# A change to a kernel

A Trainium2 kernel in raw Bass. Each change is traced through the code before it is run; then its result is given, and at the end why.

## The inputs

From the reference program:

~~~python
D_MODEL = 2048
BATCH = 1
SEQ = 256
DEPTH = 2
N_A_LAYERS = DEPTH // 2
N_B_LAYERS = DEPTH - N_A_LAYERS
SSM_EXPAND = 2
D_INNER = SSM_EXPAND * D_MODEL
SSM_HEADDIM = 64
N_SSM_HEADS = D_INNER // SSM_HEADDIM
N_SSM_GROUPS = 8
HEADS_PER_GROUP = N_SSM_HEADS // N_SSM_GROUPS
D_STATE = 128
CONV_W = 4
SSD_CHUNK = 128
GN = N_SSM_GROUPS * D_STATE
CONV_DIM = D_INNER + 2 * GN
D_IN_PROJ = D_INNER + CONV_DIM + N_SSM_HEADS
HEAD_DIM = 64
N_Q_HEADS = D_MODEL // HEAD_DIM
N_KV_HEADS = 8
Q_PER_KV = N_Q_HEADS // N_KV_HEADS
WINDOW = 128
KV_WIDTH = N_KV_HEADS * HEAD_DIM
ROPE_THETA = 10000.0
ATTN_SCALE = 1.0 / math.sqrt(HEAD_DIM)
D_FF = 4 * D_MODEL
DEEPNORM_ALPHA = (2.0 * DEPTH) ** 0.25
DEEPNORM_BETA = (8.0 * DEPTH) ** -0.25
LN_EPS = 1e-5
RMS_EPS = 1e-5
kernel_name = 'yoco_ssd_swa_sink_hybrid'
_drawn_inputs = setup_inputs
def setup_inputs(seed: int = 0) -> dict:
    key = jax.random.key(seed)
    ks = jax.random.split(key, 20)
    f32 = jnp.float32
    nrm = lambda k, shape, scale: jax.random.normal(k, shape, f32) * scale
    x = jax.random.normal(ks[0], (BATCH, SEQ, D_MODEL), f32)
    a_w_in = nrm(ks[1], (N_A_LAYERS, D_MODEL, D_IN_PROJ), D_MODEL ** -0.5)
    a_conv_w = nrm(ks[2], (N_A_LAYERS, CONV_W, CONV_DIM), CONV_W ** -0.5)
    a_conv_b = nrm(ks[3], (N_A_LAYERS, CONV_DIM), 0.02)
    dt0 = jnp.exp(jax.random.uniform(ks[4], (N_A_LAYERS, N_SSM_HEADS), f32,
                                     math.log(1e-3), math.log(1e-1)))
    a_dt_bias = dt0 + jnp.log(-jnp.expm1(-dt0))
    a_A_log = jnp.log(jax.random.uniform(ks[5], (N_A_LAYERS, N_SSM_HEADS), f32, 1.0, 16.0))
    a_D = 1.0 + nrm(ks[6], (N_A_LAYERS, N_SSM_HEADS), 0.1)
    a_norm_w = 1.0 + nrm(ks[7], (N_A_LAYERS, D_INNER), 0.02)
    a_w_out = nrm(ks[8], (N_A_LAYERS, D_INNER, D_MODEL), DEEPNORM_BETA * D_INNER ** -0.5)
    kv_w = jnp.concatenate([
        nrm(ks[9], (D_MODEL, KV_WIDTH), D_MODEL ** -0.5),
        nrm(ks[10], (D_MODEL, KV_WIDTH), DEEPNORM_BETA * D_MODEL ** -0.5)], axis=1)
    b_w_q = nrm(ks[11], (N_B_LAYERS, D_MODEL, N_Q_HEADS * HEAD_DIM), D_MODEL ** -0.5)
    b_sinks = nrm(ks[12], (N_B_LAYERS, N_Q_HEADS), 0.5)
    b_w_o = nrm(ks[13], (N_B_LAYERS, N_Q_HEADS * HEAD_DIM, D_MODEL),
                DEEPNORM_BETA * (N_Q_HEADS * HEAD_DIM) ** -0.5)
    mlp_w1 = nrm(ks[14], (DEPTH, D_MODEL, D_FF), DEEPNORM_BETA * D_MODEL ** -0.5)
    mlp_w2 = nrm(ks[15], (DEPTH, D_FF, D_MODEL), DEEPNORM_BETA * D_FF ** -0.5)
    ln_g = 1.0 + nrm(ks[16], (DEPTH, 2, D_MODEL), 0.02)
    ln_b = nrm(ks[17], (DEPTH, 2, D_MODEL), 0.02)
    return {'x': x, 'a_w_in': a_w_in, 'a_conv_w': a_conv_w, 'a_conv_b': a_conv_b,
            'a_dt_bias': a_dt_bias, 'a_A_log': a_A_log, 'a_D': a_D, 'a_norm_w': a_norm_w,
            'a_w_out': a_w_out, 'kv_w': kv_w, 'b_w_q': b_w_q, 'b_sinks': b_sinks,
            'b_w_o': b_w_o, 'mlp_w1': mlp_w1, 'mlp_w2': mlp_w2, 'ln_g': ln_g, 'ln_b': ln_b}
def setup_inputs(seed=0):
    import zlib
    import numpy as np
    out = dict(_drawn_inputs(seed))
    spreads = {}
    factors = {'a_conv_b': 6.149, 'a_norm_w': 23.728, 'b_sinks': 29.712}
    for name, (base, spread) in spreads.items():
        noise = np.random.default_rng([zlib.crc32(name.encode()), seed]).standard_normal(out[name].shape)
        drawn = base * np.exp(spread * noise) if base else spread * noise
        out[name] = __import__('jax').numpy.asarray(drawn.astype(out[name].dtype))
    for name, factor in factors.items():
        out[name] = (out[name] * factor).astype(out[name].dtype)
    return out
~~~

## The kernel

This version passes the check below. Parts that the changes do not touch are left out, as marked.

~~~python
from collections import defaultdict
from contextlib import contextmanager
import numpy as np
import concourse.bass as bass
from concourse import mybir
F32 = mybir.dt.float32
F32R = mybir.dt.float32r
ACT = mybir.ActivationFunctionType
ALU = mybir.AluOpType
AX = mybir.AxisListType
P = 128
T = 256
NH = T // P
D = 2048
KT = D // P
# ... lines 16 to 18 left out
HD = 64
GW = GH * HD
DS = 128
NHD = NG * GH
# ... lines 23 to 26 left out
BLK = 512
# ... lines 28 to 33 left out
RAW = 4
# ... lines 35 to 37 left out
SLAB_CHUNKS = 32
K_ID, K_TRI, K_STRI, K_SMASK, K_AMASK, K_SEL, K_COS, K_SIN, K_END = 0, 128, 256, 384, 512, 768, 832, 896, 960
UNITS = [(b, c, j) for b in range(QB) for c in range(2) for j in range(2)]
FILLS = [("q", nb, c) for nb in (2, 3) for c in range(8)] + [
# ... lines 42 to 45 left out
OUTPUT_PIECES = [(h, slice(c, c + BLK)) for h in range(NH) for c in range(0, D, BLK)]
class Counts:
# ... lines 48 to 51 left out
    def step(self, sem):
        return 16 if sem in self.by_dma else 1
    def up(self, sem):
        self.n[sem] += 1
        return self.step(sem)
    def now(self, sem, back=0):
        return (self.base[sem] + (self.n[sem] - back)) * self.step(sem)
    def next(self, sem, k=1):
        self.n[sem] += k
# ... lines 61 to 66 stand in the diff
        per = {sem: times_of * (n - before.get(sem, 0)) for sem, n in start.items()}
        with self.eng.Fori(0, times) as i:
            for sem, k in per.items():
                if k:
                    self.base[sem] = i * k
            yield i
        for sem, n in self.n.items():
            assert n - start.get(sem, 0) == per.get(sem, 0), (sem, n - start.get(sem, 0), per.get(sem, 0))
        for sem, k in per.items():
            self.base[sem] = 0
            self.n[sem] = start[sem] + k * times
def build(nc, t, out):
    w_hi_done = nc.alloc_semaphore("w_hi_done")
    w_split = nc.alloc_semaphore("w_split")
    w_used = nc.alloc_semaphore("w_used")
    act_hi_done = nc.alloc_semaphore("act_hi_done")
    act_split = nc.alloc_semaphore("act_split")
    o_split = nc.alloc_semaphore("o_split")
    cross_out = nc.alloc_semaphore("cross_out")
    dve_step = nc.alloc_semaphore("dve_step")
# ... lines 87 to 102 left out
    rstd_ready = nc.alloc_semaphore("rstd_ready")
# ... lines 104 to 106 left out
    normed = [nc.alloc_semaphore(f"h{h}_normed") for h in range(NH)]
    dve_affine = nc.alloc_semaphore("dve_affine")
    act_affine = nc.alloc_semaphore("act_affine")
    half_done = nc.alloc_semaphore("half_done")
    centred = nc.alloc_semaphore("centred")
    res_ready = nc.alloc_semaphore("res_ready")
    f_squared = nc.alloc_semaphore("f_squared")
    k_turned = nc.alloc_semaphore("k_turned")
    q_turned = nc.alloc_semaphore("q_turned")
    maxima_ready = nc.alloc_semaphore("maxima_ready")
    exps_ready = nc.alloc_semaphore("exps_ready")
    full = [nc.alloc_semaphore(f"full{b}") for b in range(8)]
    free = [nc.alloc_semaphore(f"free{b}") for b in range(8)]
    output_ready = nc.alloc_semaphore("output_ready")
    loaded = [nc.alloc_semaphore(f"loaded{s}") for s in range(RAW)]
# ... lines 122 to 128 left out
    gains_in = nc.alloc_semaphore("gains_in")
    out_done = nc.alloc_semaphore("out_done")
    by_dma = {*loaded, *x_in, ident_in, consts_in, vectors_in, per_head_in, x_again_in, gains_in, out_done}
    at = [(nc.sbuf_base + 31) // 32 * 32]
    def place(name, shape, dt=F32, offset=None):
        size = int(np.prod(shape[1:])) * 4
        if offset is None:
            offset = at[0]
            at[0] += (size + 31) // 32 * 32
        return nc.alloc_sbuf_tensor_at(name, shape, dt, offset=offset)
# ... lines 139 to 141 left out
    actA = place("actA", [P, KT, 2, T], F32R)
    y_at = at[0]
    actB = place("actB", [P, KT, 2, T], F32R)
    yT = place("yT", [P, DI // P, T], F32, y_at)
    res_at = at[0]
    res = place("res", [P, NH, D])
# ... lines 148 to 173 left out
        def put(name, shape, dtype=F32):
            x = place(name, shape, dtype, pos[0])
            pos[0] += (int(np.prod(shape[1:])) * 4 + 31) // 32 * 32
            assert pos[0] <= limit, (name, pos[0] - limit)
            return x
        return put
    end = nc.sbuf_usable_end
    put = region(res_at, res_at + NH * D * 4)
# ... lines 182 to 185 left out
    put = region(scr, end)
# ... lines 187 to 196 left out
    put = region(y_at, y_at + KT * 2 * T * 4)
# ... lines 198 to 203 left out
    eA = put("eA", [P, NHD])
    dv = put("dv", [P, 12, NH * NHD])
    dth = place("dth", [P, 2, T], F32, y_at + 16 * 1024)
    csr = place("csr", [P, NH, NHD], F32R, y_at + 24 * 1024)
# ... lines 208 to 220 stand in the diff
    qtok = put("qtok", [P, NH, BLK])
    kz = put("kz", [P, KV, T])
    vtok = place("vtok", [P, NH, BLK], F32, sel_at)
    otok = put("otok", [P, BLK])
    put = region(scr, scr + 2 * D * 4)
# ... lines 226 to 228 left out
    ps = nc.alloc_psum_tensor("ps", [P, 8, BLK], F32)
    ss, var, rstd = small[:, 0:2], small[:, 2:4], small[:, 4:6]
    mhalf, per_gw, epsilon = [small[:, k:k + 2] for k in (8, 96, 98)]
    mvb = small[:, 10:14].rearrange("p (c k) -> p c k", c=2)
    bst = small[:, 16:64].rearrange("p (c k) -> p c k", c=2)
    mx, mm_, nm, sb_, es, rs, den, rinv = [small[:, 64 + 4 * i:68 + 4 * i] for i in range(8)]
    def column_chunk(w, r, c, n=BLK):
        rows = CH // n * P
        return w[bass.ds(r, rows), bass.ds(c, n)].rearrange("(k p) n -> p k n", p=P)
    def group_chunks(g, first=False):
        cols = [COL_B + g * DS, COL_C + g * DS] + [COL_XS + g * GW + i * P for i in range(4)]
        if first:
            cols.insert(2, COL_DT - NHD)
        for c in cols:
            for r in range(2):
                yield t["w_in"], r * CH, c, P
        for r in range(8):
            yield t["w_in"], r * 2 * P, COL_Z + g * GW, BLK
    def slab_chunks(w, row):
# ... lines 248 to 255 stand in the diff
    block = nc.Block()
    with block:
        @block.sync
        def _(e):
            C = Counts(e, by_dma)
            n = [0]
            def load(w, r, c, cols, also_next=False, wait=True):
                if wait and C.any(w_split, back=-1 if also_next else 0):
                    e.wait_ge(w_split, C.now(w_split, back=-1 if also_next else 0))
                C.n[w_split] += 1
                s = n[0] % RAW
                e.dma_start(
                    raw[:, s, :].rearrange("p (k n) -> p k n", n=cols), column_chunk(w, r, c, cols)).then_inc(
                        loaded[s], C.up(loaded[s]))
                n[0] += 1
            def load_group(g):
                for k, args in enumerate(group_chunks(g)):
                    load(*args, also_next=(k == 11), wait=(k != 12))
            def load_x(g):
                cols = slice(g * BLK, (g + 1) * BLK)
                e.dma_start(xin[:, :, cols], t["x"][0, :, cols].rearrange("(h p) n -> p h n", p=P)).then_inc(
                    x_in[g], C.up(x_in[g]))
            def load_first_group():
# ... lines 279 to 281 left out
                for k, args in enumerate(group_chunks(0, first=True)):
                    load(*args)
# ... lines 284 to 288 left out
            C.n[w_split] = 1 - RAW
            load_first_group()
            before = dict(C.n)
            load_group(1)
            with C.loop(3, before, 2) as i:
                for b in range(2):
                    load_group(2 * i + 2 + b)
            for half in range(2):
                for args in slab_chunks(t["w_out"], half * D):
# ... lines 298 to 304 stand in the diff
                        load(*args)
                for args in mlp_chunks(layer, 3):
                    load(*args)
            mlp(0)
            for w, blocks in ((t["kv_w"], 2), (t["w_q"], 2)):
                for nb in range(blocks):
                    for r in range(8):
                        load(w, r * 2 * P, nb * BLK, BLK)
            rest = [("o", nb, c) for nb in (0, 1) for c in (6, 7)] + [("o", nb, c) for nb in (2, 3) for c in range(8)]
            for kind, nb, r in FILLS + rest:
                load(t["w_q"] if kind == "q" else t["w_o"], r * 2 * P, nb * BLK, BLK)
            mlp(1)
            for h, cols in OUTPUT_PIECES:
                e.wait_ge(output_ready, C.next(output_ready))
                e.dma_start(out[0, h * P:(h + 1) * P, cols], res[:, h, cols]).then_inc(out_done, C.up(out_done))
            e.wait_ge(out_done, C.now(out_done))
        @block.tensor
        def _(e):
            C = Counts(e, by_dma)
            def emptied(b):
                if C.any(free[b]):
                    e.wait_ge(free[b], C.now(free[b]))
# ... lines 327 to 329 left out
            def chunk():
                s = C.n[w_split] % RING
                e.wait_ge(w_split, C.next(w_split))
                return s
            def row_tile(b, act, ready={}, inside={}):
                if 0 in ready:
                    e.wait_ge(act_split, C.next(act_split, ready[0]))
                fill(b)
                for h in range(2):
                    s = chunk()
                    for k in range(8):
                        kt = 8 * h + k
                        if kt and kt in ready:
                            e.wait_ge(act_split, C.next(act_split, ready[kt]))
                        if kt in inside:
                            inside[kt]()
                        w = slice(k * P, (k + 1) * P)
                        e.matmul(ps[:, b, :].rearrange("p (a n) -> p a n", a=2), whi[:, s, w], act[:, kt, :, :],
                                 start=(kt == 0), stop=False)
                        last = e.matmul(ps[:, b, T:2 * T], wlo[:, s, w], act[:, kt, 0, :],
                                        start=False, stop=(kt == KT - 1))
                    last.then_inc(w_used, C.up(w_used))
            def column_chunk_products(b0, act, c, ready=0, halfway=None):
                if ready:
                    e.wait_ge(act_split, C.next(act_split, ready))
                s = chunk()
                for k in range(2):
# ... lines 357 to 360 left out
                    for h in range(NH):
                        tk = slice(h * P, (h + 1) * P)
                        e.matmul(ps[:, b0 + h, :], act[:, kt, 0, tk], whi[:, s, w], start=(kt == 0), stop=False)
                        e.matmul(ps[:, b0 + h, :], act[:, kt, 0, tk], wlo[:, s, w], start=False, stop=False)
                        last = e.matmul(ps[:, b0 + h, :], act[:, kt, 1, tk], whi[:, s, w], start=False,
                                        stop=(kt == KT - 1))
                last.then_inc(w_used, C.up(w_used))
            def column_block(b0, act, ready=None, after=None):
                if (ready or {}).get(0, 0) == 4:
                    e.wait_ge(act_split, C.next(act_split, 4))
                    ready = {4: 4}
# ... lines 372 to 377 left out
            def column_block_by_halves(b0, act, ready=((), ()), after=((), ())):
                slots = []
                for h in range(NH):
                    fill(b0 + h)
                    tk = slice(h * P, (h + 1) * P)
                    for c in range(8):
                        if c in ready[h]:
                            e.wait_ge(act_split, C.next(act_split, ready[h][c]))
                        if h == 0:
                            slots.append(chunk())
                        for k in range(2):
                            kt = 2 * c + k
                            w = slice(k * BLK, (k + 1) * BLK)
                            hi_w, lo_w = whi[:, slots[c], w], wlo[:, slots[c], w]
                            e.matmul(ps[:, b0 + h, :], act[:, kt, 0, tk], hi_w, start=(kt == 0), stop=False)
                            e.matmul(ps[:, b0 + h, :], act[:, kt, 0, tk], lo_w, start=False, stop=False)
                            last = e.matmul(ps[:, b0 + h, :], act[:, kt, 1, tk], hi_w, start=False, stop=(kt == KT - 1))
                        if h:
                            last.then_inc(w_used, C.up(w_used))
                        elif c == 7:
                            last.then_inc(half_done, C.up(half_done))
                        if c in after[h]:
                            after[h][c]()
            def slab(act, ready=None, after=None, by_halves=None):
                for nb in range(3 if by_halves else 4):
                    column_block(2 * (nb % 2), act, ready if nb == 0 else None, after if nb == 0 else None)
                if by_halves:
                    column_block_by_halves(2, act, after=((), by_halves))
            def transposes(b, tiles, counted=True):
                fill(b, counted)
                for i, x in enumerate(tiles):
                    last = e.transpose(ps[:, b, i * P:(i + 1) * P], x, ident[:, :])
                last.then_inc(full[b], C.up(full[b]))
# ... lines 411 to 415 left out
            def vector_transposes():
                e.wait_ge(vectors_in, C.next(vectors_in, 6))
                fill(6)
                for k in range(5):
                    last = e.transpose(ps[:, 6, k * 48:(k + 1) * 48], vst[0:48, k, :], ident[0:48, 0:48])
                last = e.transpose(ps[:, 6, 240:272], nst[0:32, :], ident[0:32, 0:32])
                last.then_inc(full[6], C.up(full[6]))
                fill(7)
                for k in range(2):
                    last = e.transpose(ps[:, 7, k * 64:(k + 1) * 64], gst[0:64, k, :], ident[0:64, 0:64])
# ... lines 426 to 432 left out
            def dt_sums():
# ... lines 434 to 436 left out
                for c in range(NH):
                    last = e.matmul(ps[:, 4, c * NHD:(c + 1) * NHD], kst[:, K_TRI:K_TRI + P],
# ... lines 439 to 446 left out
            def s1(par):
# ... lines 448 to 452 left out
                for c in range(NH):
                    tk = slice(c * P, (c + 1) * P)
                    last = e.matmul(ps[:, 6, (1 + c) * P:(2 + c) * P], xT[:, par, 0, tk], xT[:, par, 1, tk],
                                    start=True, stop=True)
                last.then_inc(full[6], C.up(full[6]))
            def seg(c, hh, b):
# ... lines 459 to 462 left out
                for h in range(4):
                    last = e.matmul(ps[:, b, h * P:(h + 1) * P], sel8[:, 4 * hh + h, :], cs2[:, c, :],
# ... lines 465 to 473 left out
            def intra(c, b):
                e.wait_ge(m_ready, C.next(m_ready))
                fill(b)
                for h in range(GH):
                    last = e.matmul(ps[:, b, h * HD:(h + 1) * HD], em[:, c, h * P:(h + 1) * P],
                                    xdt[:, c, h * HD:(h + 1) * HD], start=True, stop=True)
                last.then_inc(full[b], C.up(full[b]))
# ... lines 481 to 509 left out
            def group(par, prev):
                pieces = {0: lambda: s1(prev), 1: s2, 2: s3, 3: s4, 4: lambda: s5(prev)}
                for i in range(6):
                    row_tile(i % 2, actA)
                    if i in pieces:
                        pieces[i]()
                    if i == 0:
                        C.n[xT_ready] += 6
                column_block(2, actA, after={5: [s67]})
            first_group()
            before = dict(C.n)
            group(1, 0)
            with C.loop(3, before, 2):
                group(0, 1)
                group(1, 0)
            def norm_transposes(h, g):
                e.wait_ge(normed[h], C.next(normed[h]))
                transposes(4 + g, [res[:, h, (4 * g + i) * P:(4 * g + i + 1) * P] for i in range(4)],
                           counted=False)
            def during(h):
                return {2 + g: (lambda g=g: norm_transposes(h, g)) for g in range(4)}
            s1(1)
# ... lines 532 to 553 stand in the diff
                    transposes(6 + h, [qtok[:, h, i * P:(i + 1) * P] for i in range(4)])
            def q_transposes(h):
                if h == 0:
                    e.wait_ge(q_turned, C.next(q_turned))
# ... lines 558 to 560 left out
            def scores(b, c, j):
                kv = 2 * b + j
                if c == 0:
# ... lines 564 to 566 left out
                    for i in range(4):
                        last = e.matmul(ps[:, 4, i * P:(i + 1) * P], qT[:, i, 0:P], kz[:, kv, 0:P],
                                        start=False, stop=(i == 3))
                    last.then_inc(full[4], C.up(full[4]))
                    return
                for half in range(2):
# ... lines 573 to 576 left out
                    for i in range(2):
                        last = e.matmul(ps[:, 4 + half, i * T:(i + 1) * T], qT[:, 2 * half + i, P:T], kz[:, kv, :],
                                        start=False, stop=(i == 1))
                    last.then_inc(full[4 + half], C.up(full[4 + half]))
# ... lines 581 to 588 left out
            def values(b, c, j):
# ... lines 590 to 593 left out
                for i in range(4):
                    for kc in range(1 + c):
                        last = e.matmul(ps[:, 6, i * HD:(i + 1) * HD], pT[:, (1 + c) * i + kc, :],
                                        vtok[:, kc, kv * HD:(kv + 1) * HD], start=(kc == 0), stop=(kc == c))
                last.then_inc(full[6], C.up(full[6]))
# ... lines 599 to 661 left out
        def _(e):
# ... lines 663 to 670 left out
            def step():
                C.n[w_used] += 1
                if C.n[w_hi_done] < TOTAL and C.any(w_used, back=RING - 1 - LEAD):
                    e.wait_ge(w_used, C.now(w_used, back=RING - 1 - LEAD))
                split_weights()
            def products():
                e.wait_ge(w_used, C.now(w_used))
            def hi(dst, src):
                e.activation(dst, src, ACT.Copy).then_inc(act_hi_done, C.up(act_hi_done))
            def tiles(b):
                return ps[:, b, :].rearrange("p (t n) -> p t n", n=P)
# ... lines 682 to 834 left out
            before = dict(C.n)
# ... lines 836 to 863 left out
            for _ in range(2 * SLAB_CHUNKS - 9 - 6):
                step()
            C.n[act_split] += 2 * 8
            def affine(l, h, g, buf):
                bank = 4 + g
                e.wait_ge(full[bank], C.next(full[bank]))
# ... lines 870 to 914 stand in the diff
                    if i == 0:
                        cross(15, 4, mcross)
# ... lines 917 to 933 stand in the diff
                    for j in range(2):
                        rows = slice(j * HD, (j + 1) * HD)
                        last = e.activation(kz[rows, :, h * P:(h + 1) * P].rearrange("p (t j) n -> p t j n", j=2)[:, :, j, :],
                                            tiles(6 + h)[rows, :, :], ACT.Copy)
                    last.then_inc(free[6 + h], C.up(free[6 + h]))
            def qT_out(h):
                e.wait_ge(full[7 - h], C.next(full[7 - h]))
                e.activation(qT[:, :, h * P:(h + 1) * P], tiles(7 - h), ACT.Copy).then_inc(
# ... lines 942 to 955 left out
            def pT_out():
                e.wait_ge(full[6], C.next(full[6]))
                e.activation(pT[:, 0:4, :], tiles(6), ACT.Copy).then_inc(free[6], C.up(free[6]))
            def o_hi(u):
                b, c, _ = UNITS[u]
# ... lines 961 to 988 left out
            e.wait_ge(res_ready, C.next(res_ready, 2))
# ... lines 990 to 1004 left out
        def _(e):
# ... lines 1006 to 1014 left out
            def step():
                C.n[w_used] += 1
                split_weights()
            def products():
                e.wait_ge(w_used, C.now(w_used))
            def lo(dst, src, hi_part, done=act_split):
                e.wait_ge(act_hi_done, C.next(act_hi_done))
                e.tensor_tensor(dst, src, hi_part.bitcast(F32), ALU.subtract).then_inc(done, C.up(done))
            def tiles(b):
                return ps[:, b, :].rearrange("p (t n) -> p t n", n=P)
# ... lines 1025 to 1028 left out
            def x_lo(g):
                for h in range(NH):
                    b = 2 + (2 * g + h) % 6
                    e.wait_ge(full[b], C.next(full[b]))
                    tk = slice(h * P, (h + 1) * P)
# ... lines 1034 to 1263 left out
            before = dict(C.n)
# ... lines 1265 to 1288 left out
            def block_stats(nb, h):
                b = 2 * (nb % 2) + h
                e.wait_ge(free[b], C.now(free[b]))
                e.bn_stats(bst[:, h, nb * 6:(nb + 1) * 6], res[:, h, nb * BLK:(nb + 1) * BLK]).then_inc(
# ... lines 1293 to 1321 left out
            for i in range(8, 2 * SLAB_CHUNKS - 6):
                if i > 8:
                    step()
                if i % 8 == 0:
                    add_block(i // 8 % 4 + (-1 if i // 8 % 4 else 3), stats=i > SLAB_CHUNKS, first=i <= SLAB_CHUNKS)
            def half_statistics(h, slab_end):
                if h == 0:
                    e.wait_ge(half_done, C.next(half_done))
                else:
                    e.wait_ge(w_used, slab_end)
                add(3, h)
                block_stats(3, h)
                e.wait_ge(dve_step, C.now(dve_step))
                e.bn_aggr(mvb[:, h, :], bst[:, h, :]).then_inc(mean_var_ready, C.up(mean_var_ready))
                e.wait_ge(mean_var_ready, C.now(mean_var_ready))
            def affine(l, h, g, buf):
                e.wait_ge(full[4 + g], C.next(full[4 + g]))
# ... lines 1339 to 1384 stand in the diff
                r = res[:, h, cols]
                if k == 0:
                    e.wait_ge(gains_in, C.next(gains_in, 2))
                    e.wait_ge(normed[1], C.now(normed[1]))
                if part == 0:
                    e.scalar_tensor_tensor(r, r, ALPHA, gb[:, 0, cols], ALU.mult, ALU.mult).then_inc(
                        dve_step, C.up(dve_step))
                else:
                    e.wait_ge(dve_step, C.now(dve_step))
                    ins = e.scalar_tensor_tensor(r, gb[:, 1, cols], ALPHA, r, ALU.mult, ALU.add)
                    if k < 15:
                        ins.then_inc(dve_step, C.up(dve_step))
                    else:
                        ins.then_inc(res_ready, C.up(res_ready))
            def last_norm():
                slab_end = C.now(w_used, back=-7)
                e.wait_ge(gains_in, C.next(gains_in, 2))
                for h in range(NH):
                    half_statistics(h, slab_end)
                    pieces = [cols for hh, cols in OUTPUT_PIECES if hh == h]
                    for cols in pieces:
                        e.scalar_tensor_tensor(res[:, h, cols], res[:, h, cols], mvb[:, h, 0:1], gb[:, 0, cols],
                                               ALU.subtract, ALU.mult).then_inc(centred, C.up(centred))
                    e.wait_ge(rstd_ready, C.next(rstd_ready))
                    e.wait_ge(centred, C.now(centred))
                    for cols in pieces:
                        e.scalar_tensor_tensor(res[:, h, cols], res[:, h, cols], rstd[:, h:h + 1], gb[:, 1, cols],
                                               ALU.mult, ALU.add).then_inc(output_ready, C.up(output_ready))
            def relu2(i):
                b = 4 + i % 2
                e.wait_ge(cross_out, C.next(cross_out))
                e.tensor_tensor(fb[:, i % 2, :], ps[:, b, 0:T], mcross[:, i % 2, :], ALU.add).then_inc(
                    free[b], C.up(free[b]))
                e.wait_ge(free[b], C.now(free[b]))
                e.scalar_tensor_tensor(fsq[:, i % 2, :], fb[:, i % 2, :], 0.0, fb[:, i % 2, :],
# ... lines 1420 to 1434 stand in the diff
                        relu2(15)
                    if i == 1:
                        f_lo(15)
                    if i and i % 8 == 0:
                        add_block(i // 8 - 1, final)
# ... lines 1440 to 1457 stand in the diff
                    c_ = cosb[:, h, :].unsqueeze(1).unsqueeze(1).broadcast_to([P, 8, 2, 32])
                    s = sinb[:, h, :].unsqueeze(1).broadcast_to([P, 8, 32])
                    xa = ropeA[:, :].rearrange("p (h a d) -> p h a d", a=2, d=32)
                    xb = ropeB[:, :].rearrange("p (h a d) -> p h a d", a=2, d=32)
                    e.wait_ge(dve_step, C.now(dve_step))
                    e.tensor_tensor(xa, x, c_, ALU.mult)
                    e.tensor_tensor(xb[:, :, 0, :], x[:, :, 1, :], s, ALU.mult)
                    e.tensor_tensor(xb[:, :, 1, :], x[:, :, 0, :], s, ALU.mult).then_inc(free[b0 + h], C.up(free[b0 + h]))
                    e.wait_ge(free[b0 + h], C.now(free[b0 + h]))
                    for a, op in ((0, ALU.subtract), (1, ALU.add)):
                        yield h, a, xa, xb, op
            def k_rope():
                products()
# ... lines 1471 to 1478 left out
            def q_rope(b0, used, halves=range(NH)):
                e.wait_ge(w_used, used)
# ... lines 1481 to 1488 left out
            def maxima(b, c, j):
# ... lines 1490 to 1496 left out
                e.scalar_tensor_tensor(mm_, mx, SCALE, sk, ALU.mult, ALU.max).then_inc(dve_step, C.up(dve_step))
                e.wait_ge(dve_step, C.now(dve_step))
                e.tensor_tensor(sb_, sk, mm_, ALU.subtract)
                e.tensor_scalar(nm, mm_, -1.0, None, ALU.mult).then_inc(maxima_ready, C.up(maxima_ready))
# ... lines 1501 to 1505 left out
            def output(b, c, j):
                e.wait_ge(full[6], C.next(full[6], 2))
                e.wait_ge(dve_step, C.now(dve_step))
                e.tensor_tensor(
                    otok[:, j * T:(j + 1) * T].rearrange("p (h d) -> p h d", d=HD),
                    ps[:, 6, 0:T].rearrange("p (h d) -> p h d", d=HD),
                    rinv.unsqueeze(2).broadcast_to([P, 4, HD]), ALU.mult).then_inc(free[6], C.up(free[6]))
            def pT_out():
                e.wait_ge(full[7], C.next(full[7]))
                e.tensor_copy(pT[:, 4:8, :], tiles(7)).then_inc(free[7], C.up(free[7]))
            def o_lo(u):
                b, c, _ = UNITS[u]
# ... lines 1518 to 1520 left out
            def attention(used):
                taken = iter(FILLS)
                def next_step():
                    kind, nb, c = next(taken)
                    step()
                    if kind == "q" and c == 7:
                        used[nb] = C.n[w_used] + 1
# ... lines 1528 to 1592 left out
        def _(e):
# ... lines 1594 to 1597 left out
            def group_rstd():
                e.tensor_tensor(var, ss, per_gw, ALU.mult).then_inc(pool_step, C.up(pool_step))
# ... lines 1600 to 1602 left out
                e.tensor_tensor(rstd, var, mhalf, ALU.pow).then_inc(rstd_ready, C.up(rstd_ready))
            def norm_rstd():
                for h in range(NH):
                    e.wait_ge(mean_var_ready, C.next(mean_var_ready))
                    e.tensor_tensor(var[:, h:h + 1], mvb[:, h, 1:2], epsilon[:, h:h + 1], ALU.add).then_inc(
                        pool_step, C.up(pool_step))
                    e.wait_ge(pool_step, C.now(pool_step))
                    e.tensor_tensor(rstd[:, h:h + 1], var[:, h:h + 1], mhalf[:, h:h + 1], ALU.pow).then_inc(
# ... lines 1611 to 1630 left out
            before = dict(C.n)
# ... lines 1632 to 1638 left out
            for h in range(NH):
                e.dma_start(res[:, h, :], t["x"][0, h * P:(h + 1) * P, :]).then_inc(x_again_in, C.up(x_again_in))
            def gains(l):
                for i, src in enumerate((t["ln_g"], t["ln_b"])):
                    e.dma_start(gb[:, i, :], src[l // 2, l % 2:l % 2 + 1, :].broadcast_to([P, D])).then_inc(
                        gains_in, C.up(gains_in))
            norm_rstd()
            e.wait_ge(w_used, C.next(w_used, 2 + NG * GROUP_CHUNKS + 2 * SLAB_CHUNKS))
            gains(0)
            e.wait_ge(res_ready, C.next(res_ready))
            gains(1)
            norm_rstd()
            e.wait_ge(o_split, C.next(o_split, 2 * QB))
            e.wait_ge(res_ready, C.next(res_ready))
            gains(2)
            norm_rstd()
            e.wait_ge(res_ready, C.next(res_ready))
            gains(3)
            norm_rstd()
FULLS = {0: {4: 26, 5: 27, 6: 35, 7: 26}, 2: {4: 46, 5: 39, 6: 76, 7: 51}}
TOTAL = 2 + NG * GROUP_CHUNKS + 2 * SLAB_CHUNKS + 8 * 2 * SLAB_CHUNKS + 16 + 32 + 32
def constants():
    i = np.arange(P)
    c = np.zeros((P, K_END), np.float32)
    c[:, K_ID:K_ID + P] = np.eye(P)
    c[:, K_TRI:K_TRI + P] = i[:, None] <= i[None, :]
    c[:, K_STRI:K_STRI + P] = i[:, None] > i[None, :]
# ... lines 1666 to 1697 left out
~~~

## The check

Each version is built for the chip and then run in the instruction-level simulator with its race detector on. The run must end, and the outputs must be finite and agree with the reference within bounds. A version can fail by a data race, a semaphore race, a deadlock, NaN or inf, wrong values, a read of memory that it has not written, or a refusal by the build. The simulator fills memory that was never written with NaN and refuses most reads of bytes that still belong to an earlier tile.

## Change 1, to the kernel above

~~~diff
--- before.py
+++ after.py
@@ -61,6 +61,8 @@
         return self.now(sem)
     def any(self, sem, back=0):
         return not isinstance(self.base[sem], int) or self.n[sem] > back
+    def one_pass_back(self, counts):
+        return {**self.n, **{sem: self.n[sem] - k for sem, k in counts.items()}}
     @contextmanager
     def loop(self, times, before, times_of):
         start = dict(self.n)
@@ -208,13 +210,14 @@
     cshl = place("cshl", [P, NH, 2, NHD], F32, y_at + 25 * 1024)
     assert y_at + 16 * 1024 > y_at + 4 * (K_END + 5 * P + P + 2 * P + 3 * NHD + 12 * P)
     act1 = place("act1", [P, KT, 2, T], F32R, scr)
-    hf_early = place("hf_early", [P, 2, BLK], F32, y_at)
+    hf_early = place("hf_early", [P, 2, BLK], F32, y_at + 28 * 1024)
     gb = place("gb", [P, 2, D], F32, scr)
     put = region(scr + 2 * D * 4, end)
     mcross = put("mcross", [P, 2, T])
     fb = put("fb", [P, 2, T])
     fsq = put("fsq", [P, 2, T])
     hf = put("hf", [P, 2, BLK])
+    ftok = put("ftok", [P, NH, BLK])
     put = region(scr + 2 * D * 4, end)
     ropeA = put("ropeA", [P, BLK])
     ropeB = put("ropeB", [P, BLK])
@@ -248,8 +251,11 @@
         for nb in range(4):
             for r in range(8):
                 yield w, row + r * 2 * P, nb * BLK, BLK
-    def mlp_chunks(layer, s):
-        for i in range(16):
+    def mlp_chunks(layer, s, first=False):
+        if first:
+            for r in range(8):
+                yield t["w1"][layer], r * 2 * P, s * D, BLK
+        for i in range(4 if first else 0, 16):
             for r in range(2):
                 yield t["w1"][layer], r * CH, s * D + i * P, P
         yield from slab_chunks(t["w2"][layer], s * D)
@@ -298,7 +304,7 @@
                     load(*args)
             def mlp(layer):
                 before = dict(C.n)
-                for args in mlp_chunks(layer, 0):
+                for args in mlp_chunks(layer, 0, first=True):
                     load(*args)
                 with C.loop(2, before, 1) as i:
                     for args in mlp_chunks(layer, i + 1):
@@ -532,22 +538,33 @@
             slab(actA, ready={0: 1, 2: 1, 4: 1, 6: 1},
                  after={0: [s2], 1: [s3], 3: [s4], 5: [lambda: s5(1)], 7: [s67]})
             slab(act1, ready={0: 1, 2: 1, 4: 1, 6: 1}, by_halves=during(0))
-            def mlp_slab(first, by_halves=None):
+            def column_block_at_norm(after=()):
+                pieces = {0: 1, 2: 1, 4: 1, 6: 1}
+                turned = {3 + g: (lambda g=g: norm_transposes(1, g)) for g in range(4)}
+                column_block_by_halves(0, actA, ready=(pieces, pieces), after=(turned, after))
+            def f_transposes(h):
+                emptied(h)
+                transposes(6 + h, [ftok[:, h, i * P:(i + 1) * P] for i in range(4)], counted=False)
+            def mlp_slab(by_halves=None):
                 for i in range(16):
-                    row_tile(4 + i % 2, actA, ready={0: 1, 4: 1, 8: 1, 12: 1} if first and i == 0 else {})
+                    row_tile(4 + i % 2, actA)
                 slab(actB, ready={c: 2 for c in range(8)}, by_halves=by_halves)
+            def first_mlp_slab():
+                column_block_at_norm(after={7: lambda: f_transposes(0)})
+                for i in range(4, 16):
+                    row_tile(4 + i % 2, actA)
+                    if i == 4:
+                        f_transposes(1)
+                slab(actB, ready={c: 2 for c in (0, 2, 3, 4, 5, 6, 7)})
             def mlp(by_halves):
-                e.wait_ge(act_split, C.next(act_split, 4))
-                for g in range(4):
-                    norm_transposes(1, g)
-                before = dict(C.n)
-                mlp_slab(True)
-                before[act_split] += 4
-                with C.loop(2, before, 1):
-                    mlp_slab(False)
-                mlp_slab(False, by_halves)
+                first_mlp_slab()
+                slab_counts = {w_split: 2 * SLAB_CHUNKS, w_used: 2 * SLAB_CHUNKS, act_split: 16, free[4]: 8, free[5]: 8,
+                               **{free[b]: 2 for b in range(4)}}
+                with C.loop(2, C.one_pass_back(slab_counts), 1):
+                    mlp_slab()
+                mlp_slab(by_halves)
             mlp(during(0))
-            column_block_by_halves(0, actA, ready=({0: 4}, {0: 1, 2: 1, 4: 1, 6: 1}), after=(during(1), ()))
+            column_block_at_norm()
             def k_transposes():
                 e.wait_ge(k_turned, C.next(k_turned))
                 for h in range(NH):
@@ -870,45 +887,58 @@
                 e.wait_ge(act_split, C.now(act_split))
                 for i in range(4):
                     kt = 4 * g + i
-                    last = e.activation(buf[:, 1, i * P:(i + 1) * P], ps[:, bank, i * P:(i + 1) * P], ACT.Identity,
+                    last = e.activation(buf[:, g % 2, i * P:(i + 1) * P], ps[:, bank, i * P:(i + 1) * P], ACT.Identity,
                                         bias=lnb[:, l, kt:kt + 1], scale=lng[:, l, kt:kt + 1])
                 last.then_inc(act_affine, C.up(act_affine))
                 e.wait_ge(act_affine, C.now(act_affine))
-                normed_hi(h, g, 1, buf)
-            def normed_hi(h, g, way, buf):
-                hi(actA[:, 4 * g:4 * g + 4, 0, h * P:(h + 1) * P], buf[:, way, :].rearrange("p (t n) -> p t n", n=P))
+                normed_hi(h, g, buf)
+            def normed_hi(h, g, buf):
+                hi(actA[:, 4 * g:4 * g + 4, 0, h * P:(h + 1) * P],
+                   buf[:, g % 2, :].rearrange("p (t n) -> p t n", n=P))
             def affine_of_dve(h, g, buf):
                 C.n[full[4 + g]] += 1
                 e.wait_ge(dve_affine, C.next(dve_affine))
-                normed_hi(h, g, 0, buf)
-            def norm(l, buf, taken=6):
-                n = iter(range(taken))
-                def next_step():
-                    if next(n, None) is not None:
-                        step()
-                for h in range(NH):
-                    if h == 0 or taken > 6:
-                        next_step()
-                        next_step()
-                    affine(l, h, 0, buf)
-                    affine_of_dve(h, 1, buf)
-                    C.n[act_split] += 1
-                    next_step()
-                    affine(l, h, 2, buf)
-                    affine_of_dve(h, 3, buf)
-                    C.n[act_split] += 3
-                    next_step()
-                for _ in range(taken):
-                    next_step()
+                normed_hi(h, g, buf)
+            def norm(l, buf):
+                step()
+                step()
+                affine(l, 0, 0, buf)
+                step()
+                affine(l, 0, 1, buf)
+                step()
+                step()
+                C.n[act_split] += 1
+                affine(l, 0, 2, buf)
+                step()
+                C.n[act_split] += 1
+                affine(l, 0, 3, buf)
+                step()
+                step()
+                C.n[act_split] += 1
+                affine(l, 1, 0, buf)
+                affine_of_dve(1, 1, buf)
+                C.n[act_split] += 2
+                affine(l, 1, 2, buf)
+                affine_of_dve(1, 3, buf)
+                C.n[act_split] += 3
             def f_hi(i):
                 e.wait_ge(f_squared, C.next(f_squared))
                 hi(actB[:, i, 0, :], fsq[:, i % 2, :])
-            def mlp_slab(taken=0):
-                for i in range(SLAB_CHUNKS):
+            def ftok_hi(h):
+                e.wait_ge(full[6 + h], C.next(full[6 + h]))
+                hi(actB[:, 0:4, 0, h * P:(h + 1) * P], tiles(6 + h))
+            def mlp_slab(first=False, taken=0):
+                for i in range(2 if first else 0, SLAB_CHUNKS):
                     step()
+                    if first and i < 10:
+                        if i == 9:
+                            ftok_hi(0)
+                        continue
+                    if first and i == 10:
+                        ftok_hi(1)
                     if i and i % 2 == 0:
                         cross(i // 2 - 1, 4, mcross)
-                    if i > 1 and i % 2:
+                    if i > (10 if first else 1) and i % 2:
                         f_hi(i // 2 - 1)
                 for i in range(SLAB_CHUNKS - taken):
                     step()
@@ -917,17 +947,18 @@
                     if i == 1:
                         f_hi(15)
             def mlp(taken=0):
-                before = dict(C.n)
-                mlp_slab()
-                with C.loop(2, before, 1):
+                mlp_slab(first=True)
+                slab_counts = {w_hi_done: 2 * SLAB_CHUNKS, w_used: 2 * SLAB_CHUNKS, cross_out: 16, f_squared: 16,
+                               act_hi_done: 16, **{x: 16 for x in loaded}}
+                with C.loop(2, C.one_pass_back(slab_counts), 1):
                     mlp_slab()
-                mlp_slab(taken)
+                mlp_slab(taken=taken)
             for b, k in FULLS[0].items():
                 C.n[full[b]] = k
             norm(0, hf_early)
             mlp(6)
-            C.n[act_split] += 4 * 16
-            norm(1, hf, 8)
+            C.n[act_split] += 4 * 16 - 2
+            norm(1, hf)
             def kz_out():
                 for h in range(NH):
                     e.wait_ge(full[6 + h], C.next(full[6 + h]))
@@ -1339,46 +1370,46 @@
                 e.wait_ge(act_split, C.now(act_split))
                 for i in range(4):
                     kt = 4 * g + i
-                    last = e.tensor_scalar(buf[:, 0, i * P:(i + 1) * P], ps[:, 4 + g, i * P:(i + 1) * P],
+                    last = e.tensor_scalar(buf[:, g % 2, i * P:(i + 1) * P], ps[:, 4 + g, i * P:(i + 1) * P],
                                            lng[:, l, kt:kt + 1], lnb[:, l, kt:kt + 1], ALU.mult, ALU.add)
                 last.then_inc(dve_affine, C.up(dve_affine))
                 e.wait_ge(dve_affine, C.now(dve_affine))
-            def normed_lo(h, g, way, buf):
-                if way:
+            def normed_lo(h, g, buf, by_act=True):
+                if by_act:
                     C.n[full[4 + g]] += 1
                 tk = slice(h * P, (h + 1) * P)
-                lo(actA[:, 4 * g:4 * g + 4, 1, tk], buf[:, way, :].rearrange("p (t n) -> p t n", n=P),
+                lo(actA[:, 4 * g:4 * g + 4, 1, tk], buf[:, g % 2, :].rearrange("p (t n) -> p t n", n=P),
                    actA[:, 4 * g:4 * g + 4, 0, tk])
-            def norm(l, buf, taken=6):
+            def centre(h):
+                e.wait_ge(rstd_ready, C.next(rstd_ready))
+                for g in range(4):
+                    r = res[:, h, g * BLK:(g + 1) * BLK]
+                    e.tensor_scalar(r, r, mvb[:, h, 0:1], rstd[:, h:h + 1], ALU.subtract, ALU.mult).then_inc(
+                        normed[h], C.up(normed[h]))
+            def norm(l, buf):
                 slab_end = C.now(w_used, back=-7)
-                n = iter(range(taken))
-                def next_step():
-                    if next(n, None) is not None:
-                        step()
-                for h in range(NH):
-                    half_statistics(h, slab_end)
-                    if h == 0 or taken > 6:
-                        next_step()
-                    e.wait_ge(rstd_ready, C.next(rstd_ready))
-                    for g in range(4):
-                        r = res[:, h, g * BLK:(g + 1) * BLK]
-                        e.tensor_scalar(r, r, mvb[:, h, 0:1], rstd[:, h:h + 1], ALU.subtract, ALU.mult).then_inc(
-                            normed[h], C.up(normed[h]))
-                    if h == 0 or taken > 6:
-                        next_step()
-                    affine(l, h, 1, buf)
-                    normed_lo(h, 0, 1, buf)
-                    normed_lo(h, 1, 0, buf)
-                    if h == 0 or taken > 6:
-                        next_step()
-                    affine(l, h, 3, buf)
-                    normed_lo(h, 2, 1, buf)
-                    normed_lo(h, 3, 0, buf)
-                    next_step()
-                for _ in range(taken):
-                    next_step()
-                if taken > 6:
-                    C.n[half_done] += 1
+                half_statistics(0, slab_end)
+                step()
+                centre(0)
+                step()
+                normed_lo(0, 0, buf)
+                step()
+                normed_lo(0, 1, buf)
+                step()
+                step()
+                half_statistics(1, slab_end)
+                normed_lo(0, 2, buf)
+                step()
+                centre(1)
+                normed_lo(0, 3, buf)
+                step()
+                step()
+                normed_lo(1, 0, buf)
+                affine(l, 1, 1, buf)
+                normed_lo(1, 1, buf, by_act=False)
+                normed_lo(1, 2, buf)
+                affine(l, 1, 3, buf)
+                normed_lo(1, 3, buf, by_act=False)
             def residual(k):
                 h, nb, part = k // 8, k // 2 % 4, k % 2
                 cols = slice(nb * BLK, (nb + 1) * BLK)
@@ -1420,15 +1451,35 @@
                                                    ALU.max, ALU.mult).then_inc(f_squared, C.up(f_squared))
             def f_lo(i):
                 lo(actB[:, i, 1, :], fsq[:, i % 2, :], actB[:, i, 0, :])
+            def ftok_relu2(h):
+                if h == 0:
+                    e.wait_ge(half_done, C.next(half_done))
+                else:
+                    products()
+                e.scalar_tensor_tensor(ftok[:, h, :], ps[:, h, :], 0.0, ps[:, h, :], ALU.max, ALU.mult).then_inc(
+                    free[h], C.up(free[h]))
+            def ftok_lo(h):
+                C.n[full[6 + h]] += 1
+                lo(actB[:, 0:4, 1, h * P:(h + 1) * P], tiles(6 + h), actB[:, 0:4, 0, h * P:(h + 1) * P])
             def mlp_slab(first=False, final=False):
-                for i in range(SLAB_CHUNKS):
+                for i in range(2 if first else 0, SLAB_CHUNKS):
                     step()
+                    if first and 12 <= i < 28:
+                        residual(i - 12)
+                    if first and i < 10:
+                        if i == 2:
+                            ftok_relu2(0)
+                        if i == 8:
+                            ftok_relu2(1)
+                        if i == 9:
+                            ftok_lo(0)
+                        continue
+                    if first and i == 10:
+                        ftok_lo(1)
                     if i and i % 2 == 0:
                         relu2(i // 2 - 1)
-                    if i > 1 and i % 2:
+                    if i > (10 if first else 1) and i % 2:
                         f_lo(i // 2 - 1)
-                    if first and 6 <= i < 22:
-                        residual(i - 6)
                 for i in range(SLAB_CHUNKS - (6 if final else 0)):
                     step()
                     if i == 0:
@@ -1440,18 +1491,19 @@
                 if not final:
                     after_products(lambda: add_block(3))
             def mlp():
-                before = dict(C.n)
                 mlp_slab(first=True)
-                for sem, k in ((res_ready, 1), (gains_in, 2), (dve_step, 15)):
-                    before[sem] = before.get(sem, 0) + k
-                with C.loop(2, before, 1):
+                slab_counts = {w_split: 2 * SLAB_CHUNKS, w_hi_done: 2 * SLAB_CHUNKS, w_used: 2 * SLAB_CHUNKS,
+                               cross_out: 16, free[4]: 8, free[5]: 8, **{free[b]: 2 for b in range(4)},
+                               f_squared: 16, act_hi_done: 16, act_split: 16}
+                with C.loop(2, C.one_pass_back(slab_counts), 1):
                     mlp_slab()
                 mlp_slab(final=True)
             C.n[rstd_ready] += NG
             assert all(C.n[full[b]] == k for b, k in FULLS[0].items())
             norm(0, hf_early)
             mlp()
-            norm(1, hf, 8)
+            norm(1, hf)
+            C.n[half_done] += 1
             def rope(b0, halves=range(NH)):
                 for h in halves:
                     x = ps[:, b0 + h, :].rearrange("p (h a d) -> p h a d", a=2, d=32)
~~~

### Trace

1. Hunks in order.
   - `one_pass_back` supplies loop-start counts.
   - `hf_early` moves to `y_at + 28 * 1024`, and `ftok` (4 KiB) is added after `hf`.
   - `mlp_chunks(first=True)` replaces row-tile chunks 0..3 by eight column chunks.
   - PE gains `column_block_at_norm`, `f_transposes`, `first_mlp_slab` (banks 0, 1, 4..7; `half_done`, `free`, `act_split`).
   - ACT's `norm`, `ftok_hi` and `mlp_slab` change (`hf` slots by `g % 2`).
   - DVE's `norm`, `ftok_relu2`, `ftok_lo`, `mlp_slab` and residual timing change.
   - Loops use explicit counts, and `half_done` gets one catch-up.

2. Space. From `scr`: gb takes 16 KiB, mcross, fb and fsq 2 KiB each, hf 4 KiB, so ftok lies at 26..30 KiB. act1 already spans 32 KiB there, so no limit is approached. ftok overlaps act1's last tiles. Its first write waits on `half_done` of the new block, which PE issues after the act1 slab, and matmuls complete in order. The overlap closes.

3. hf_early at 28 KiB covers actB tiles 14 and 15. `ftok_hi` writes tiles 0..3 and the f pieces reach 14 only at i=31, long after the norm. csr and cshl end at 26 KiB. yT's tail there was consumed to fill act1 before that slab.

4. Chunk order. Sync yields 8 + 24 + 32 = 64 chunks. PE takes 8 by halves, then 12 row tiles of 2, then 32. These agree, and the column order `s * D` with s=0 and width 512 is f columns 0..511, the same features as tiles 0..3.

5. Are the two hf slots overwritten early? ACT writes g0 to slot 0 and g1 to slot 1. Before g2 its count is two, once `C.n[act_split] += 1` and the earlier baseline are counted relative to affine: after the first two pieces it adds 1 and waits for lo(0,0); g3 waits for lo(0,1); (1,0) waits for lo(0,2), whose slot is 0. DVE's (1,1) follows its own lo(0,3) with a wait on all its los. Then `+= 2` gives five, covering lo(1,0), before (1,2); DVE's (1,3) waits for seven, covering lo(1,1). The final `+= 3` gives eight. Every reuse is ordered.

6. Banks 4..7 for half 1. PE waits one act_split at c=0, 2, 4, 6 of half 0. After c=3 it transposes to bank 4 with two los seen; c=4 bank 5 with three; c=5 bank 6 with three; c=6 bank 7 with four. Each bank's half-0 reader is finished by then.

7. Could the interleaved norm deadlock? Both ACT and DVE make eight steps: 2, 1, 2, 1, 2 on ACT, and 1, 1, 1, 2, 1, 2 on DVE. With `slab_end = C.now(w_used, back=-7)`, DVE starts at end-7 and finishes at end+1. Half 0 at c=3 needs the fourth new chunk, but `centre(1)`, which the transposes need, comes after six steps. lo(1,0) needs only the transposes after c=3. DVE's last two steps precede its wait for half 1, so chunks for c=6, 7 are split. The previous by-halves block held eight chunks with the same lead. RING and LEAD are left out; the printed relation closes this.

8. The remaining steps start at i=2, which is end+2. At i=2 `ftok_relu2(0)` waits `half_done`; at i=8 `products()` waits end+8, all eight column chunks. At i=10 `products`-level counts cover the first row tile (chunks 8, 9), paired with `cross(4)` and `relu2(4)` in bank 4. f_lo begins at i=11 with index 4, after both ftok_lo. The parities match.

9. act_split for the first W2 slab: two ftok los plus twelve f los is 14. `(0, 2, 3, 4, 5, 6, 7)` times 2 is 14. c=0 sees both ftok halves, covering tiles 0..3. ACT's `4 * 16 - 2` is 14 + 48. These agree.

10. Loop counts: 64 chunks per slab; free[4] and free[5] 8 each; banks 0..3 2 each; loaded 16 per slot; cross_out, f_squared, act_hi_done, act_split 16. Semaphores unlisted get zero. The residual moved to i=12..27, all 16 trips, inside the first slab, so dve_step, res_ready and gains_in do not move in the loop.

11. f_transposes: `emptied(h)` waits `free[h]`, incremented by ftok_relu2. Banks 6 and 7 were last read by the norm's half-1 affines; PE saw their los at c=4 and c=6 of half 1. ftok_lo follows the hi through act_hi_done, so ACT and DVE do not share a bank in time. half_done: DVE waits for both slab and ftok blocks, and the KV block is skipped by the added one. `after=(turned, ())` iterates safely when empty.

12. Is the new DVE operand legal? `e.scalar_tensor_tensor(ftok[:, h, :], ps[:, h, :], 0.0, ps[:, h, :], ALU.max, ALU.mult)` takes both tensor inputs from PSUM. The Trainium skill's PSUM page states that a VectorE instruction may take at most one tensor input from PSUM, and that given two, the chip reads the second as zeros without reporting an error. The exemption is for pointer scalars and match pairs; neither applies, since both inputs are [128, 512] streams. The untouched `relu2` first adds PSUM into `fb` in SBUF and then squares `fb` from SBUF, so it never has this form. `lo`, `rope` and `output` each pair at most one PSUM input with an SBUF one.

13. Consequence by the rule: max(x, 0) times 0 makes ftok zero, removing 512 of 8192 hidden features in each MLP. That is finite and wrong where the machine is modelled so; a builder enforcing the rule refuses the operand before any run. Nothing else reconstructs those features: actB tiles 0..3 come only from ftok.

14. Weighing. Counters, slots and bank orders close. The two-PSUM-input instruction violates a stated operand rule on every schedule. The earliest place it can be met is the build's operand check; without one, wrong values follow, and only a simulator that ignores the rule would let it through. The forecast is a refusal by the build, with wrong values the next likeliest.

Verdict before the run: the build refuses it (chance of passing: 30 in 100).

### Result

The version was refused by the build.

~~~text
AssertionError: scalar_tensor_tensor: in0 and in1 cannot both be in PSUM; an instruction reads at most one non-scalar input from PSUM (copy one to SBUF first)
  line 1504, in _: mlp()
  line 1494, in mlp: mlp_slab(first=True)
  line 1471, in mlp_slab: ftok_relu2(0)
  line 1459, in ftok_relu2: e.scalar_tensor_tensor(ftok[:, h, :], ps[:, h, :], 0.0, ps[:, h, :], ALU.max, ALU.mult).then_inc(
~~~

## Trying a fix

Step 12 found it: `ftok_relu2(0)` passes `ps[:, h, :]` as both in0 and in1. One must come from SBUF. Separately, `f_transposes` adds one `full[6]` and one `full[7]` in the first MLP, so `FULLS[2]` likely needs 77 and 52.

~~~diff
--- before.py
+++ after.py
@@ -1457,5 +1457,7 @@
                 else:
                     products()
-                e.scalar_tensor_tensor(ftok[:, h, :], ps[:, h, :], 0.0, ps[:, h, :], ALU.max, ALU.mult).then_inc(
+                e.tensor_scalar(ftok[:, h, :], ps[:, h, :], 0.0, None, ALU.max).then_inc(dve_step, C.up(dve_step))
+                e.wait_ge(dve_step, C.now(dve_step))
+                e.scalar_tensor_tensor(ftok[:, h, :], ftok[:, h, :], 0.0, ps[:, h, :], ALU.max, ALU.mult).then_inc(
                     free[h], C.up(free[h]))
             def ftok_lo(h):
@@ -1708,5 +1710,5 @@
             gains(3)
             norm_rstd()
-FULLS = {0: {4: 26, 5: 27, 6: 35, 7: 26}, 2: {4: 46, 5: 39, 6: 76, 7: 51}}
+FULLS = {0: {4: 26, 5: 27, 6: 35, 7: 26}, 2: {4: 46, 5: 39, 6: 77, 7: 52}}
 TOTAL = 2 + NG * GROUP_CHUNKS + 2 * SLAB_CHUNKS + 8 * 2 * SLAB_CHUNKS + 16 + 32 + 32
 def constants():
~~~

The rectified copy reaches SBUF before the product, leaving one PSUM input; relu(x) times x is relu(x) squared. `free[h]` still rises once, after the product. The two extra `dve_step` increments fall outside the loop, whose count for it stays zero. The new table entries follow the added transposes, though their use lies in left-out lines. Hidden risks are those counts and the unprinted ring lead, a possible deadlock or race. Chance of passing: 77 in 100.

The patched version passed the check.

The run confirms that the build accepts the split square and that the patched version passes; it was not run on a chip. The patch cures the fault and keeps the column block. It adds one VectorE instruction for each half, and `free[h]` rises only after the second read of the bank. The `FULLS[2]` hunk agrees with the two added transposes' counts, but the try guessed at its left-out use, and no run tested it alone.

## Why change 1 failed

Match pairs apart, the build admits at most one non-scalar PSUM input to an instruction, and the Trainium skill's PSUM page states the same rule for VectorE. Naming one slice twice still makes two inputs. Before the change `relu2` kept to the rule: its first instruction adds one PSUM input and `mcross` into `fb`, and the square reads `fb` in SBUF twice.

A second fault, a miscounted total, is inferred, since the use of `FULLS[2]` lies in left-out lines. As the printed assertion on `FULLS[0]` shows, a value in `FULLS` has to equal the number of increments that its bank's `full` semaphore has had by that point; each call of `f_transposes` adds one, after four transposes. The refusal hid this miscount, and its effect was not run.

On a chip. The build refuses this version, so no program exists and nothing reaches a chip.

The trace in hindsight. The forecast was right. Step 12 decided it.

Step 5 is false in "Before g2 its count is two": one `C.n[act_split] += 1` precedes `affine(l, 0, 2, buf)`, so the count is the baseline plus one.

Step 14 is false in "Counters, slots and bank orders close": the change left `FULLS[2]` at its old totals although `f_transposes` adds to `full[6]` and `full[7]` in the first MLP; the patched version has 77 and 52. Step 11 looked at these transposes without counting them there.

The result settles the open doubt between a refusal and wrong values. Step 7 rested on left-out `RING` and `LEAD`.

To carry over. When a change has a VectorE instruction read PSUM, count its non-scalar PSUM inputs, the same slice named twice included. When it adds increments of a semaphore, recount the hard-coded totals of that semaphore.
